# A change to a kernel

A Trainium2 kernel in raw Bass. Each change is traced through the code before it is run; then its result is given, and at the end why.

## The inputs

From the reference program:

~~~python
D_MODEL = 1024
BATCH = 1
SEQ = 256
DEPTH = 2
GRID_W = 64
CTX_LEN = 256
N_MOD = 9
NA_HEADS = 8
HEAD_DIM = 64
NA_WIDTH = NA_HEADS * HEAD_DIM
NA_KH = 8
NA_KW = 16
POOL_GROUPS = 4
POOL_CH = 128
POOL_WIDTH = POOL_GROUPS * POOL_CH
POOL_WINDOWS = (2, 4, 8, 16)
MIX_WIDTH = NA_WIDTH + POOL_WIDTH
IN_WIDTH = 3 * NA_WIDTH + POOL_WIDTH
D_FF = 2816
ROPE_THETA = 10000.0
ROPE_PAIRS = HEAD_DIM // 4
RMS_EPS = 1e-6
NEG_INF = -1e30
N_MIXERS = 2
N_ATTN_LAYERS = (DEPTH + 1) // 2
N_MLSTM_LAYERS = DEPTH // 2
DIL_CONFIGS = ((128, 1), (512, 4), (2048, 16))
N_GROUPS = len(DIL_CONFIGS)
ATTN_HEADS = 8
ATTN_HEAD_DIM = 128
ATTN_WIDTH = ATTN_HEADS * ATTN_HEAD_DIM
ATTN_IN_WIDTH = N_GROUPS * 3 * ATTN_WIDTH
ROT_DIM = ATTN_HEAD_DIM // 4
ROPE_THETA_2 = 500000.0
BLOCK = 128
MLSTM_HEADS = 8
MLSTM_QK_DIM = D_MODEL // 2 // MLSTM_HEADS
MLSTM_V_DIM = D_MODEL // MLSTM_HEADS
QK_WIDTH = MLSTM_HEADS * MLSTM_QK_DIM
MLSTM_CHUNK = 64
CONV_WIDTH = 4
_drawn_inputs = setup_inputs
def setup_inputs(seed=0):
    out = dict(first_inputs(seed))
    for name, value in second_inputs(seed + 1).items():
        if name != "x":
            out[name + "_2"] = value
    return out
def setup_inputs(seed=0):
    import zlib
    import numpy as np
    out = dict(_drawn_inputs(seed))
    spreads = {}
    factors = {'na_rpb': 8.0,
     'attn_norm_2': 2.963,
     'mlstm_conv_b_2': 26.423,
     'mlstm_ig_bias_2': 64.0,
     'mlstm_norm_2': 3.299,
     'mlstm_fg_bias_2': 43.776,
     'mlstm_head_gain_2': 5.546}
    for name, (base, spread) in spreads.items():
        noise = np.random.default_rng([zlib.crc32(name.encode()), seed]).standard_normal(out[name].shape)
        drawn = base * np.exp(spread * noise) if base else spread * noise
        out[name] = jnp.asarray(drawn.astype(out[name].dtype))
    for name, factor in factors.items():
        out[name] = (out[name] * factor).astype(out[name].dtype)
    return out
~~~

## The kernel

This version passes the check below. Parts that the changes do not touch are left out, as marked.

~~~python
from contextlib import ExitStack
import numpy as np
import concourse.bass as bass
from concourse import mybir
F32 = mybir.dt.float32
F32R = mybir.dt.float32r
I32 = mybir.dt.int32
ALU = mybir.AluOpType
ACT = mybir.ActivationFunctionType
AX = mybir.AxisListType.X
D = 1024
DFF = 2816
# ... lines 13 to 38 left out
    def up(self, *names):
        self.n += self.by
        for name in names:
            assert self.table.get(name, self.n) == self.n and (self.known or name not in self.table), (name, self.n)
            self.table[name] = self.n
        return self.sem, self.by
    def at(self, name):
        return self.sem, self.table[name] if self.known else 1
# ... lines 47 to 49 left out
    def wait_ge(self, sem, value):
        if self.had.get(sem.name, 0) < value:
            self.had[sem.name] = value
            self.e.wait_ge(sem, value)
class Dry:
    def then_inc(self, sem, by):
        return self
# ... lines 57 to 60 left out
class Ring:
    def __init__(self):
        self.queue, self.of, self.before = [(b, None) for b in range(NP)], {}, {}
# ... lines 64 to 66 left out
    def full(self, fill):
        self.queue.append((self.of[fill], fill))
class Feed:
# ... lines 70 to 76 left out
        self.next, self.count, self.through = 0, 0, set()
        self.hold, self.until = False, 8
        self.sums, self.picked, self.summed, self.rest = 0, 0, [], []
    def unit(self):
        return self.order[self.count]
# ... lines 82 to 109 left out
    def pick(self):
        l, v, h = self.summed.pop(0)[0]
        if h == 1:
            self.rest.append((l, v, self.count))
# ... lines 114 to 119 left out
    def every(self):
        while self.summed:
            yield self.pick()
# ... lines 123 to 128 stand in the diff
MO_AT = [(), (), (), (), (0,), (1,), (2, 3), (4,), (5,), (6,), (7,), ()]
SIDE = {(0, 0): [(0, 2), (0, 3), (0, 4), (0, 6)], (0, 1): [(1, 0), (1, 1), (1, 2, 1)],
        (1, 0): [(1, 3), (1, 4), (1, 6), (1, 5, 1)]}
def weight_stream(a):
    def kview(w, c0, c1):
        return w[:, c0:c1].rearrange("(k p) n -> p k n", p=128)
    def units_of(step):
        kind = step[0]
        if kind == "mod":
            w = kview(a["w_mod"][step[1]], step[2] * D, step[2] * D + D)
# ... lines 139 to 171 left out
    def push(step, kind, n=None):
        for u in units_of(step)[:n]:
            stream.append(u + (kind, None))
# ... lines 175 to 187 left out
    for l in range(2):
        push_gu(gu1[l, 0], (l, 0))
        for j, u in enumerate(units_of(("out", dn1[l, 0], NF))):
            stream.append(u + ("cut", None))
            if j in (1, 3, 5, 7):
                what = (l, 7, (j - 1) // 4, (j - 1) // 2 % 2)
                stream.append(side_src(*what) + ("side", what))
        push(("mod", l, 5), "plain", 2 if l else None)
        for g in range(4):
            push(("cols", a["w_in"][l], 512 * g), "cut")
        push(("out", a["w_out"][l], 8), "cut")
        push(("mod", l, 8), "plain")
        push_gu(gu1[l, 1], (l, 1))
        push(("out", dn1[l, 1], NF), "cut")
        if l == 0:
# ... lines 203 to 211 stand in the diff
    at["mlstm"] = len(stream)
    mw = a["mlstm_w_in_2"][0]
    push(("cols", mw, 1024), "cut")
    push(("gates", mw), "cut")
    for j in range(4):
        push(("rows", mw, 256 * j), "cut")
    for j in range(1, 4):
        push(("cols", mw, 1024 + 512 * j), "cut")
    push(("out", a["mlstm_w_out_2"][0], 8), "cut")
    push_gu(a["ffn_w_in_2"][1])
    push(("out", a["ffn_w_out_2"][1], NF), "cut")
# ... lines 223 to 231 left out
def build(nc, a, out):
    with ExitStack() as ctx:
# ... lines 234 to 241 left out
        Hhi = sb("Hhi", [128, 8, 512], F32R)
        Hlo = sb("Hlo", [128, 8, 512], F32R)
# ... lines 244 to 257 left out
        T, A, V, G = [Steps(sem(n)) for n in ("matmul_done", "scalar_done", "vector_done", "pool_done")]
# ... lines 259 to 264 left out
        def at(off, *dims):
            n = int(np.prod(dims))
            assert off + n <= AR, (off, n)
            v = arena[:, off:off + n]
            if len(dims) == 2:
                v = v.rearrange("p (a b) -> p a b", a=dims[0])
            elif len(dims) == 3:
                v = v.rearrange("p (a b c) -> p a b c", a=dims[0], b=dims[1])
            return v
# ... lines 274 to 283 left out
        HS = [hs[:, i, :] for i in range(2)]
        TQ = [XN[i][:, 512 * j:512 * j + 512] for j in range(2) for i in range(2)]
        U0 = 6144
        MROW = U0 + 11264
# ... lines 288 to 290 left out
        ACT_AT = U0
        QT, KT, VX, UU = [at(U0 + 2048 * i, 4, 512) for i in range(4)]
        S = [at(U0 + 8192, 512), at(U0 + 8704, 512)]
        PT_AT = U0 + 9216
# ... lines 295 to 298 left out
        ZQ = [S[0], S[1]] + [at(PT_AT + 1024 * i, 512) for i in range(2)]
        SR = [S[0], S[1]] + [XN[i][:, 512 * j:512 * j + 512] for i in range(2) for j in range(2)]
# ... lines 301 to 309 stand in the diff
        XP = [at(U0 + 8192, 260), at(U0 + 8452, 260)]
        CV = [at(U0 + 8712, 256), at(U0 + 8968, 256)]
        DW = [at(U0 + 9992 + 384 * i, 384) for i in range(8)]
# ... lines 313 to 370 left out
        def bk(fill):
            return ps[bank_of.get(fill, 0)]
# ... lines 373 to 379 left out
        def tensor_program(e):
            w, feed, ring = Waits(e), Feed(units, order), Ring()
            def bank(fill):
                b = bank_of[fill] = ring.take(fill)
                if ring.before[fill] is not None:
                    w.wait_ge(*freed(ring.before[fill]))
                return ps[b]
            def mm3(o, L, R, start, stop):
                e.matmul(o, L[0], R[1], start=start, stop=False)
                e.matmul(o, L[1], R[0], start=False, stop=False)
                return e.matmul(o, L[0], R[0], start=False, stop=stop)
            def unit(k, m, ahead=0):
                n = feed.order[feed.count + ahead]
                assert units[n][1:3] == (k, m), (n, units[n][1:3], k, m)
                w.wait_ge(*V.at(("lo", n)))
                v = lambda t: t.rearrange("p (k m) -> p k m", k=k)
                return n, (v(hi_of(n)), v(lo_of(n)))
            def through():
                feed.use()
                for _ in feed.due():
                    pass
            def plain(l, v, h):
                fill = ("row", l, v, h)
                b = bank(fill)
                for u in range(2):
# ... lines 405 to 410 left out
                    if u == 1:
                        i.then_inc(*T.up(("unit", n), fill))
                        ring.full(fill)
                    else:
                        i.then_inc(*T.up(("unit", n)))
# ... lines 416 to 466 left out
            def gate_up(P, N):
                for j in range(NF // 2):
                    fills = [(g, P, j, s) for g in "gu" for s in range(2)]
                    bs = {f: bank(f) for f in fills}
# ... lines 471 to 486 left out
            def out_product(P, nk, left):
                nt = TILES[P]
                bs = {(t, h): bank(("y", P, t, h)) for t in range(nt) for h in range(2)}
                for j in range(nk // 2):
# ... lines 491 to 493 left out
                    for k, tiles in [(k, [t]) for t in range(nt) for k in ks] if last else [(k, range(nt)) for k in ks]:
                        L = left(k)
# ... lines 496 to 514 left out
            def down(P, N):
                def left(k):
                    w.wait_ge(*V.at(("plo", P, k)))
                    if k == 0 and N == 512:
                        return HS[0], HS[1]
                    o = 256 if N == 256 else 0
                    return Hhi[:, k % 8, o:o + N], Hlo[:, k % 8, o:o + N]
                out_product(P, NF, left)
            def from_H(P, off=0):
                out_product(P, 8, lambda k: (Hhi[:, k, off:512], Hlo[:, k, off:512]))
            def project(name, tts, flush):
                bs = {t: bank((*name, t)) for t in tts}
                for u in range(2):
                    n, (hi, lo) = unit(4, 512)
                    for t in tts:
                        for k in range(4):
                            kt = 4 * u + k
                            i = mm3(bs[t], (Hhi[:, kt, 128 * t:128 * t + 128], Hlo[:, kt, 128 * t:128 * t + 128]),
                                    (hi[:, k, :], lo[:, k, :]), kt == 0, kt == 7)
                        if t == tts[-1]:
                            i.then_inc(*T.up((*name, t), ("unit", n))) if u else i.then_inc(*T.up(("unit", n)))
# ... lines 536 to 542 left out
            def mixer(l):
                P, n_items = f"M{l}", 32 if l == 0 else 16
                tts = [[0, 1, 2, 3] if l == 0 or g in (1, 2) else [0, 1] for g in range(4)]
                later = []
                def flush():
                    for g, t in later:
                        b = bank(("tt", l, g, t))
                        w.wait_ge(*(G.at(("z", l, g, t)) if t < 2 else A.at(("z", l, g, t))))
                        for k in range(4):
                            i = e.transpose(b[:, 128 * k:128 * k + 128], ZQ[t][:, 128 * k:128 * k + 128], ident())
                        i.then_inc(*T.up(("tt", l, g, t)))
                        ring.full(("tt", l, g, t))
                    later.clear()
# ... lines 556 to 563 left out
                def scores(n):
                    h, qt = items[n]
                    p0, hp, k0 = 64 * (h % 2), h // 2, 0 if qt < 2 else 256
                    b = bank(("sc", l, n))
                    w.wait_ge(*A.at(("tt", l, 1, tts[1][-1])))
                    e.matmul(b[:, 0:512 - k0], QT[p0:p0 + 64, hp, 128 * qt:128 * qt + 128], KT[p0:p0 + 64, hp, k0:512],
                             start=True, stop=True).then_inc(*T.up(("sc", l, n)))
                    ring.full(("sc", l, n))
                def turns(n):
                    nb = 4 if items[n][1] < 2 else 2
                    b = bank(("pt", l, n))
                    w.wait_ge(*V.at(("p", l, n)))
                    for k in range(nb):
                        i = e.transpose(b[:, 128 * k:128 * k + 128], SR[n % 6][:, 128 * k:128 * k + 128], ident())
                    i.then_inc(*T.up(("pt", l, n)))
                    ring.full(("pt", l, n))
                def values(n):
# ... lines 581 to 587 left out
                    w.wait_ge(*A.at(("pt", l, n)))
# ... lines 589 to 625 left out
            def attention():
                later = []
                def flush():
                    for name in later:
                        t = name[-1]
                        b = bank(("at", *name))
                        w.wait_ge(*V.at(("z3", *name)))
                        for k in range(4):
                            i = e.transpose(b[:, 128 * k:128 * k + 128], XN[t][:, 128 * k:128 * k + 128], ident())
                        i.then_inc(*T.up(("at", *name)))
                        ring.full(("at", *name))
                    later.clear()
                items = [(h, qt) for h in range(4) for qt in range(2)]
                def scores(half, n):
                    h, qt = items[n]
                    N = 128 * (qt + 1)
                    w.wait_ge(*A.at(("at", half, 2, 1, 1)))
                    for gs in ((0, 1, 2),) if qt == 0 else ((0, 1), (2,)):
# ... lines 644 to 656 stand in the diff
                        w.wait_ge(*V.at(("p3", half, n)))
                        for i_, g in enumerate(gs):
                            for k in range(qt + 1):
                                o = 128 * (qt + 1) * i_ + 128 * k
                                c = 128 * (qt + 1) * g + 128 * k
# ... lines 662 to 698 stand in the diff
                    bs = [bank(("vo", j, t)) for t in range(2)]
                    for i, (u, t) in enumerate(order):
                        if u not in got:
                            got[u] = unit(4, 512, u - (feed.count - start))
                        n, (hi, lo) = got[u]
                        for k in range(4):
                            kt = 4 * u + k
                            c = mm3(bs[t], (Hhi[:, kt, 128 * t:128 * t + 128], Hlo[:, kt, 128 * t:128 * t + 128]),
                                    (hi[:, k, :], lo[:, k, :]), kt == 0, kt == 7)
                        names = [("unit", n), ("vo_rows", j, u)] if t else []
# ... lines 709 to 769 left out
                i.then_inc(*T.up("gates", ("unit", n)))
                ring.full("gates")
                through()
                for j in range(4):
                    n, (hi, lo) = unit(8, 256)
                    for s in range(2):
# ... lines 776 to 779 left out
                        if s == 1:
                            i.then_inc(*T.up(("qk", j, s), ("unit", n)))
# ... lines 782 to 813 left out
            def heads_product():
                def left(k):
                    if k == 4:
                        head_turn(1)
                    w.wait_ge(*V.at(("hlo", "HO", 1, k // 4)))
                    return Hhi[:, k, :], Hlo[:, k, :]
# ... lines 820 to 834 left out
            for l in range(2):
# ... lines 836 to 840 left out
                from_H(f"M{l}")
                pre(f"F{l}1")
                gate_up(f"F{l}1", 512 if l == 0 else 256)
# ... lines 844 to 850 stand in the diff
            pre("ML")
            mlstm()
# ... lines 853 to 856 left out
        def scalar_program(e):
            w, feed = Waits(e), Feed(units, order)
            def advance():
                for n in feed.due():
                    if kind_of[n] == "cut":
                        w.wait_ge(*landed(n).at(n))
                        if nth[n] >= CUT:
                            w.wait_ge(*T.at(("unit", cuts[nth[n] - CUT])))
                        e.activation(hi_of(n), slot(n), ACT.Copy).then_inc(*A.up(("hi", n)))
            def through():
                feed.use()
                advance()
# ... lines 869 to 906 left out
            def hi_part(P, i, hb, tq, pos):
                w.wait_ge(*(V if hb == 0 else A).at(("ev", P, i, hb)))
                w.wait_ge(*H_FREE[P])
                e.activation(Hhi[:, 4 * hb:4 * hb + 4, pos:pos + 128], tq.rearrange("p (k t) -> p k t", k=4),
                             ACT.Copy).then_inc(*A.up(("hhi", P, i, hb)))
# ... lines 912 to 954 left out
            def part(P, N, k):
                if k >= NF:
                    return
                hi = HS[0] if k == 0 and N == 512 else Hhi[:, k % 8, 256:512] if N == 256 else Hhi[:, k % 8, 0:N]
# ... lines 959 to 966 left out
                e.activation(hi, at(ACT_AT, NF, N)[:, k, :], ACT.Copy).then_inc(*A.up(("phi", P, k)))
# ... lines 968 to 985 left out
            def out_product(nk, used):
                for j in range(nk // 2):
                    last = j == nk // 2 - 1
                    if not last:
                        used(2 * j)
                        used(2 * j + 1)
                    feed.hold = last
                    through()
            def down(P, N):
                out_product(NF, lambda k: part(P, N, k + 4))
            def project(evac, tts, flush):
                through()
                flush()
                through()
                for t in tts:
                    evac(t)
            def mixer(l):
# ... lines 1003 to 1005 left out
                later = []
                def flush():
                    for g, t in later:
                        f = ("tt", l, g, t)
                        w.wait_ge(*T.at(f))
                        e.activation((QT, KT)[g][:, :, 128 * t:128 * t + 128], bk(f).rearrange("p (k t) -> p k t", k=4),
                                     ACT.Copy, scale=0.125 if g == 0 else 1.0).then_inc(*A.up(f, ("free", f)))
                    later.clear()
                def evac(g, t):
                    f = ("pj", l, g, t)
                    if g < 2 and t >= 2:
                        w.wait_ge(*T.at(f))
                        if g:
                            w.wait_ge(*T.at(("tt", l, 0, t))) if l == 0 else None
                        e.activation(ZQ[t], bk(f), ACT.Copy).then_inc(*A.up(("z", l, g, t), ("free", f)))
                    elif g >= 2:
                        w.wait_ge(*T.at(f))
                        e.activation((VX if g == 2 else UU)[:, t, :], bk(f), ACT.Copy).then_inc(*A.up(f, ("free", f)))
# ... lines 1024 to 1032 left out
                def scores(n):
                    N = 512 if items[n][1] < 2 else 256
                    f, o = ("sc", l, n), item(n)
                    if n >= 6:
                        w.wait_ge(*T.at(("pt", l, n - 6)))
# ... lines 1038 to 1044 left out
                def turns(n):
                    h, qt = items[n]
                    nb = 4 if qt < 2 else 2
                    f, g = ("pt", l, n), n // 2 % 2
                    w.wait_ge(*T.at(f))
                    if n >= 4:
                        w.wait_ge(*T.at(("pvn", l, n - 4 + (1 - qt % 2))))
                    e.activation(PT[g][:, 0:nb, 128 * (qt % 2):128 * (qt % 2) + 128],
                                 bk(f)[:, 0:128 * nb].rearrange("p (k t) -> p k t", k=nb),
                                 ACT.Copy).then_inc(*A.up(f, ("free", f)))
                def values(n):
                    h, qt = items[n]
                    if qt % 2 and h % 2:
                        f, o = ("pv", l, h // 2, qt // 2), 256 * (qt // 2)
                        w.wait_ge(*T.at(f))
                        e.activation(Hhi[:, h // 2, o:o + 256], bk(f)[:, 0:256], ACT.Copy).then_inc(
                            *A.up(("vhi", l, h // 2, qt // 2)))
# ... lines 1062 to 1070 left out
                for g in range(4):
# ... lines 1072 to 1075 left out
                    e.activation(S[q][:, 0:N], bk(f)[:, 0:N], ACT.Copy).then_inc(*A.up(f, ("free", f)))
# ... lines 1077 to 1081 left out
                    e.activation(XN[q][:, 0:N], bk(f)[:, 0:N], ACT.Copy, scale=vec[:, o:o + 1]).then_inc(
                        *A.up(f, ("free", f)))
                    w.wait_ge(*A.at(f))
                    e.activation(Hhi[:, 4 + g, 0:N], XN[q][:, 0:N], ACT.Copy).then_inc(*A.up(("yhi", l, g)))
            def attention():
                later = []
                def flush():
                    for name in later:
# ... lines 1090 to 1096 stand in the diff
                def evac(half, g, t, i):
                    f = ("ap", half, g, t, i)
                    w.wait_ge(*T.at(f))
                    if t < 2:
                        for s, name in z3_free[i]:
                            w.wait_ge(*s.at(name))
# ... lines 1103 to 1122 stand in the diff
                        m = 128 * (qt + 1)
# ... lines 1124 to 1154 stand in the diff
                        if t:
                            through()
                        if u:
                            w.wait_ge(*T.at(("vo", j, t)))
                            e.activation((VM if j < 2 else OG)[:, t, 512 * (j % 2):512 * (j % 2) + 512],
                                         bk(("vo", j, t)), ACT.Copy if j < 2 else ACT.Sigmoid).then_inc(
# ... lines 1161 to 1171 left out
                def turned_scores(h):
# ... lines 1173 to 1175 left out
                    e.activation(ST[h % 2], bk(("mt", h))[:, 0:384], ACT.Copy).then_inc(
# ... lines 1177 to 1184 left out
                def evac(j, s):
# ... lines 1186 to 1191 left out
                    e.activation(XP[s][:, 3:259], bk(f)[:, 0:256], ACT.Copy).then_inc(*A.up(("xp", j, s)))
# ... lines 1193 to 1201 left out
                def head_parts(hb):
# ... lines 1203 to 1211 left out
                    for t in range(2):
                        w.wait_ge(*(A if t else V).at(("ev", "HO", t, hb)))
                        e.activation(Hhi[:, 4 * hb:4 * hb + 4, 128 * t:128 * t + 128],
                                     tq[t].rearrange("p (k t) -> p k t", k=4), ACT.Copy).then_inc(
# ... lines 1216 to 1232 left out
                e.activation(GS[0:16, :], bk("gates")[0:16, 0:256], ACT.Copy).then_inc(
# ... lines 1234 to 1277 left out
            for l in range(2):
# ... lines 1279 to 1288 left out
                out_product(8, lambda k: None)
                post(f"M{l}", TILES[f"M{l}"])
                pre(f"F{l}1")
                gate_up(f"F{l}1", 512 if l == 0 else 256)
                down(f"F{l}1", 512 if l == 0 else 256)
# ... lines 1294 to 1300 stand in the diff
            down("G0", 256)
            post("G0", 2)
            pre("ML")
            mlstm()
            out_product(8, lambda k: None)
# ... lines 1306 to 1310 left out
        def vector_program(e):
# ... lines 1312 to 1316 left out
            def advance():
                for n in feed.due():
                    if kind_of[n] == "cut":
                        w.wait_ge(*A.at(("hi", n)))
                        e.tensor_tensor(lo_of(n), slot(n), hi_of(n).bitcast(F32), ALU.subtract).then_inc(
# ... lines 1322 to 1348 left out
            def through():
                feed.use()
                advance()
# ... lines 1352 to 1357 left out
                e.tensor_tensor(r, bk(f)[0:2, :], bg[0:2, 0, :], ALU.add).then_inc(*V.up(("free", f)))
# ... lines 1359 to 1381 left out
                    e.tensor_tensor(mtmp[:, :, :], pv, bT, ALU.add).then_inc(*V.up(("free", f)))
# ... lines 1383 to 1454 left out
            def lo_part(P, i, hb, tq, pos):
                hi = Hhi[:, 4 * hb:4 * hb + 4, pos:pos + 128]
# ... lines 1457 to 1500 left out
            def part(P, N, k):
# ... lines 1502 to 1504 left out
                hi, lo = Hhi[:, k % 8, o:o + N], Hlo[:, k % 8, o:o + N]
                if k == 0 and N == 512:
                    hi, lo = HS
# ... lines 1508 to 1529 left out
            def out_product(nk, used):
                for j in range(nk // 2):
                    last = j == nk // 2 - 1
                    if not last:
                        used(2 * j)
                        used(2 * j + 1)
                    feed.hold = last
                    through()
            def down(P, N):
                out_product(NF, lambda k: part(P, N, k + 4))
            def project(evac, tts):
                through()
                through()
                for t in tts:
                    evac(t)
            def mixer(l):
                n_items = 32 if l == 0 else 16
                tts = [[0, 1, 2, 3] if l == 0 or g in (1, 2) else [0, 1] for g in range(4)]
                def evac(g, t):
# ... lines 1549 to 1576 left out
                def scores(n):
# ... lines 1578 to 1581 left out
                    if qt < 2:
                        z, i0 = SR[n % 6], 2 if qt == 0 else 0
                        if n >= 6:
                            w.wait_ge(*T.at(("pt", l, n - 6)))
# ... lines 1586 to 1597 left out
                def divide(n):
                    N, o = 512 if items[n][1] < 2 else 256, item(n)
                    z = SR[n % 6][:, 0:N]
                    w.wait_ge(*A.at(("ex", l, n)))
                    e.reciprocal(sm(o + 3), sm(o + 2)).then_inc(*V.up(("rd", l, n)))
                    w.wait_ge(*V.at(("rd", l, n)))
                    e.tensor_scalar(z, z, sm(o + 3), None, ALU.mult).then_inc(*V.up(("p", l, n)))
                def values(n):
                    h, qt = items[n]
                    if qt % 2 and h % 2:
                        f, o = ("pv", l, h // 2, qt // 2), 256 * (qt // 2)
                        w.wait_ge(*A.at(("vhi", l, h // 2, qt // 2)))
                        e.tensor_tensor(Hlo[:, h // 2, o:o + 256], bk(f)[:, 0:256],
                                        Hhi[:, h // 2, o:o + 256].bitcast(F32), ALU.subtract).then_inc(
                            *V.up(("vlo", l, h // 2, qt // 2), ("free", f)))
# ... lines 1613 to 1621 left out
                for g in range(4):
                    w.wait_ge(*A.at(("yhi", l, g)))
                    e.tensor_tensor(Hlo[:, 4 + g, 0:N], XN[g % 2][:, 0:N], Hhi[:, 4 + g, 0:N].bitcast(F32),
                                    ALU.subtract).then_inc(*V.up(("ylo", l, g)))
            def attention():
                def evac(half, g, t, i):
# ... lines 1628 to 1647 left out
                z3_user = [[], []]
                items = [(h, qt) for h in range(4) for qt in range(2)]
# ... lines 1650 to 1658 stand in the diff
                        w.wait_ge(*T.at(f))
                        c, m = 384 * qt + N * gs[0], N * len(gs)
# ... lines 1661 to 1665 left out
                    e.tensor_reduce(sm(o), z, AX, ALU.max).then_inc(*V.up(("mx3", half, n)))
                    w.wait_ge(*V.at(("mx3", half, n)))
# ... lines 1668 to 1696 stand in the diff
                        if t:
                            through()
# ... lines 1699 to 1711 left out
                def gate_end():
# ... lines 1713 to 1717 left out
                    e.tensor_tensor(CO, E, DE, ALU.subtract).then_inc(*V.up("co"))
# ... lines 1719 to 1725 left out
                    e.tensor_tensor(LF, MF, LN, ALU.subtract).then_inc(*V.up("lf"))
# ... lines 1727 to 1743 left out
                    e.tensor_scalar(d[:, 0:128], cs("after"), lf(0), None, ALU.mult).then_inc(*V.up(("r0", h)))
                    e.tensor_scalar(d[:, 128:256], cs("ones"), lf(1), None, ALU.mult).then_inc(*V.up(("r1", h)))
                    e.tensor_scalar(d[:, 256:384], cs("after"), lf(1), None, ALU.mult).then_inc(*V.up(("r2", h)))
# ... lines 1747 to 1813 left out
                def head_parts(hb):
# ... lines 1815 to 1820 left out
                    for t in range(2):
                        hi = Hhi[:, 4 * hb:4 * hb + 4, 128 * t:128 * t + 128]
                        w.wait_ge(*A.at(("hhi", "HO", t, hb)))
                        e.tensor_tensor(Hlo[:, 4 * hb:4 * hb + 4, 128 * t:128 * t + 128], tq[t], hi.bitcast(F32),
                                        ALU.subtract).then_inc(*V.up(("hlo", "HO", t, hb)))
# ... lines 1826 to 1935 left out
            for l in range(2):
# ... lines 1937 to 1944 left out
                out_product(8, lambda k: None)
                post(f"M{l}", TILES[f"M{l}"])
                pre(f"F{l}1")
                gate_up(f"F{l}1", 512 if l == 0 else 256)
                down(f"F{l}1", 512 if l == 0 else 256)
# ... lines 1950 to 1956 stand in the diff
            down("G0", 256)
# ... lines 1958 to 1963 left out
            out_product(8, lambda k: None)
# ... lines 1965 to 1974 left out
        def gpsimd_program(e):
# ... lines 1976 to 2001 left out
            def mixer(l):
                tts = [[0, 1, 2, 3] if l == 0 or g in (1, 2) else [0, 1] for g in range(4)]
                def evac(g):
                    for t in range(2):
                        w.wait_ge(*V.at(("rot", l, g, t)))
                        if g:
                            w.wait_ge(*T.at(("tt", l, 0, t)))
                        e.tensor_tensor(ZQ[t], XN[t][:, 0:512], XN[t][:, 512:1024], ALU.add).then_inc(
                            *G.up(("z", l, g, t)))
# ... lines 2011 to 2063 left out
        def sync_program(e):
            w = Waits(e)
            def fetch(n):
                if n >= FIRST + RAW:
                    p = n - RAW
                    if kind_of[p] == "cut":
                        w.wait_ge(*V.at(("lo", p)))
                    elif kind_of[p] == "side":
                        w.wait_ge(*V.at(("took", p)))
                    else:
                        w.wait_ge(*T.at(("unit", p)))
# ... lines 2075 to 2083 left out
            for n in range(FIRST + RAW, len(units)):
                if n == first_of["att"] + CUT + RAW:
                    o, m = CST["causal"]
                    w.wait_ge(*V.at(("hlo", "AT", 1, 1)))
# ... lines 2088 to 2124 left out
def tables():
# ... lines 2126 to 2143 left out
    def window(n, w):
        q = np.arange(n)
        lo, hi = np.clip(q - w // 2, 0, n), np.clip(q - w // 2 + w, 0, n)
# ... lines 2147 to 2177 left out
def lay_out(inputs):
    x = {k: np.ascontiguousarray(np.asarray(v)) for k, v in inputs.items()}
    def cols(v):
# ... lines 2181 to 2201 left out
~~~

## The check

Each version is built for the chip and then run in the instruction-level simulator with its race detector on. The run must end, and the outputs must be finite and agree with the reference within bounds. A version can fail by a data race, a semaphore race, a deadlock, NaN or inf, wrong values, a read of memory that it has not written, or a refusal by the build. The simulator fills memory that was never written with NaN and refuses most reads of bytes that still belong to an earlier tile. The race detector takes semaphore waits and drains, with what follows from them, as order. Queue order serves between TensorE's matmuls and transposes, except in the row-tile case below; on another engine it does not order a compute instruction's write after an earlier compute instruction's read, whatever the distance. It also counts as data races, when nothing orders them, two engines on one PSUM bank and 32-partition quadrant, reads included; two matmuls from different row tiles of one tiling mode into one bank and quadrant; and two Pool instructions in which different Q7 cores both read or both write the same 16 partitions, the cores being counted from each operand's start partition. A wait on an engine's compute instruction covers its earlier compute instructions. Most reads of SBUF or PSUM bytes last written under another tensor's name are refused, padding included.

## Change 1, to the kernel above

~~~diff
--- before.py
+++ after.py
@@ -123,6 +123,8 @@
         yield from self.finish()
 GATE = {2: (1, True), 5: (3, False), 8: (5, True)}
 PRE_GAIN = {1: 0, 4: 2, 7: 4}
+AT_ORDER = [[(g, t) for g in range(3) for t in range(3)],
+            [(g, t) for g in range(3) for t in range(2)] + [(g, 2) for g in range(3)]]
 DW_AT = [(2, 3), (4, 5), (6, 7), (), (), (), (), (), (), (), (), ()]
 MS_AT = [(), (), (0,), (1, 2), (3,), (4,), (5,), (6,), (7,), (), (), ()]
 MT_AT = [(), (), (), (0,), (1,), (2, 3), (4,), (5,), (6,), (7,), (), ()]
@@ -203,9 +205,8 @@
             push(("mod", 1, 2), "plain", 2)
     at = {"att": len(stream)}
     for h in range(2):
-        for g in range(3):
-            for t in range(3):
-                push(("cols", a["attn_w_in_2"][0], (3 * g + t) * 1024 + 512 * h), "cut")
+        for g, t in AT_ORDER[h]:
+            push(("cols", a["attn_w_in_2"][0], (3 * g + t) * 1024 + 512 * h), "cut")
     push(("out", a["attn_w_out_2"][0], 8), "cut")
     push_gu(a["ffn_w_in_2"][0])
     push(("out", a["ffn_w_out_2"][0], NF), "cut")
@@ -301,9 +302,13 @@
         ANGS = at(MROW + 3072, 192).rearrange("p (a t c) -> p a t c", a=6, t=2)
         rope = cs("rope").rearrange("p (t c d) -> p t c d", t=2, c=2)
         px = cs("pool_x").rearrange("p (g t) -> p g t", g=4)
-        Q3, K3, V3 = at(U0, 12, 256), at(U0 + 3072, 12, 256), at(U0 + 6144, 6, 512)
-        S3 = [at(MROW + 768 * i, 768) for i in range(4)]
-        P3 = [at(1152, 3, 384), at(2304, 3, 384)]
+        Q3 = [[at(U0 + 1024 * g, 4, 256) for g in range(3)],
+              [at(o, 4, 256) for o in (U0 + 9216, U0, U0 + 1024)]]
+        K3 = [[at(U0 + 3072 + 1024 * g, 4, 256) for g in range(3)],
+              [at(o, 4, 256) for o in (U0 + 10240, U0 + 3072, U0 + 4096)]]
+        V3 = [at(U0 + 6144 + 1024 * g, 2, 512) for g in range(3)]
+        S3 = [at(MROW + 768 * i, 768) for i in range(3)]
+        P3 = [at(o, 3, 384) for o in (1152, 2304, MROW + 2304, MROW + 3456)]
         CA = at(0, 1152)
         QK = at(U0, 8, 256)
         VM, OG, HO = at(U0 + 2048, 2, D), at(U0 + 4096, 2, D), at(U0 + 6144, 2, D)
@@ -644,13 +649,13 @@
                         f = ("as", half, n, gs[0])
                         b = bank(f)
                         for i_, g in enumerate(gs):
-                            i = e.matmul(b[:, N * i_:N * i_ + N], Q3[:, 4 * g + h, 128 * qt:128 * qt + 128],
-                                         K3[:, 4 * g + h, 0:N], start=True, stop=True)
+                            i = e.matmul(b[:, N * i_:N * i_ + N], Q3[half][g][:, h, 128 * qt:128 * qt + 128],
+                                         K3[half][g][:, h, 0:N], start=True, stop=True)
                         i.then_inc(*T.up(f))
                         ring.full(f)
                 def turns(half, n):
                     qt = items[n][1]
-                    z = S3[n % 4]
+                    z = S3[n % 3]
                     for gs in ((0, 1, 2),) if qt == 0 else ((0, 1), (2,)):
                         f = ("ar", half, n, gs[0])
                         b = bank(f)
@@ -662,37 +667,64 @@
                                 i = e.transpose(b[:, o:o + 128], z[:, c:c + 128], ident())
                         i.then_inc(*T.up(f))
                         ring.full(f)
-                def values(half, n):
-                    h, qt = items[n]
-                    if qt == 0:
-                        return
-                    pt = P3[n // 2 % 2]
-                    f = ("av", half, n)
+                def values(half, h):
+                    pt, f = P3[h], ("av", half, h)
                     b = bank(f)
-                    w.wait_ge(*A.at(("ar", half, n, 2)))
+                    w.wait_ge(*A.at(("ar", half, 2 * h + 1, 2)))
                     w.wait_ge(*A.at(("v3", half, 2, 1)))
                     for g in range(3):
-                        e.matmul(b[:, 0:256], V3[:, 2 * g, 128 * h:128 * h + 128], pt[:, g, 0:256], start=g == 0,
+                        e.matmul(b[:, 0:256], V3[g][:, 0, 128 * h:128 * h + 128], pt[:, g, 0:256], start=g == 0,
                                  stop=False)
-                        i = e.matmul(b[:, 128:256], V3[:, 2 * g + 1, 128 * h:128 * h + 128], pt[:, g, 256:384],
+                        i = e.matmul(b[:, 128:256], V3[g][:, 1, 128 * h:128 * h + 128], pt[:, g, 256:384],
                                      start=False, stop=g == 2)
                     i.then_inc(*T.up(f))
                     ring.full(f)
+                def step(half, i):
+                    if i < 8:
+                        scores(half, i)
+                    if 0 <= i - 2 < 8:
+                        turns(half, i - 2)
+                    if half == 0 and i >= 5 and i % 2:
+                        values(half, (i - 5) // 2)
+                def project(half, g, t, step):
+                    bs = [bank(("ap", half, g, t, i)) for i in range(2)]
+                    for u in range(2):
+                        n, (hi, lo) = unit(4, 512)
+                        for i in range(2):
+                            for k in range(4):
+                                kt = 4 * u + k
+                                c = mm3(bs[i], (Hhi[:, kt, 128 * i:128 * i + 128], Hlo[:, kt, 128 * i:128 * i + 128]),
+                                        (hi[:, k, :], lo[:, k, :]), kt == 0, kt == 7)
+                            names = [("unit", n)] if i else []
+                            if u:
+                                names.append(("ap", half, g, t, i))
+                                ring.full(("ap", half, g, t, i))
+                            if names:
+                                c.then_inc(*T.up(*names))
+                            if i:
+                                through()
+                            step(2 * u + i)
+                        if u == 0:
+                            flush()
+                    if t < 2:
+                        later.extend((half, g, t, i) for i in range(2))
                 for half in range(2):
-                    for g in range(3):
-                        for t in range(3):
-                            project(("ap", half, g, t), [0, 1], flush)
-                            if t < 2:
-                                later.extend((half, g, t, i) for i in range(2))
-                    flush()
-                    for n in range(len(items) + 4):
-                        if n < len(items):
-                            scores(half, n)
-                        if 0 <= n - 2 < len(items):
-                            turns(half, n - 2)
-                        if 0 <= n - 4 < len(items):
-                            values(half, n - 4)
-                w.wait_ge(*V.at(("o3lo", 1, 7)))
+                    for p, (g, t) in enumerate(AT_ORDER[half]):
+                        if half and p < 3:
+                            project(half, g, t, lambda i: step(0, 4 * p + i))
+                        elif half and p >= 6:
+                            project(half, g, t, lambda i: step(1, 4 * (p - 6) + i))
+                        else:
+                            project(half, g, t, lambda i: None)
+                    if half == 0:
+                        flush()
+                def left(k):
+                    if k == 2:
+                        for h in range(4):
+                            values(1, h)
+                    w.wait_ge(*V.at(("o3lo", k // 4, k % 4)))
+                    return Hhi[:, k, 256:512], Hlo[:, k, 256:512]
+                out_product("AT", 8, left)
             def mlstm():
                 def vo(j, slot, order):
                     start, got = feed.count, {}
@@ -844,7 +876,6 @@
                 down(f"F{l}1", 512 if l == 0 else 256)
             pre("AT")
             attention()
-            from_H("AT", 256)
             pre("G0")
             gate_up("G0", 256)
             down("G0", 256)
@@ -1090,7 +1121,9 @@
                         g, t = name[1:3]
                         i, f = name[3], ("at", *name)
                         w.wait_ge(*T.at(f))
-                        e.activation((Q3, K3)[t][:, 4 * g:4 * g + 4, 128 * i:128 * i + 128],
+                        if name[0] and g:
+                            w.wait_ge(*T.at(("as", 0, 7, 2)))
+                        e.activation((Q3, K3)[t][name[0]][g][:, :, 128 * i:128 * i + 128],
                                      bk(f).rearrange("p (k t) -> p k t", k=4), ACT.Copy,
                                      scale=128.0 ** -0.5 if t == 0 else 1.0).then_inc(*A.up(f, ("free", f)))
                     later.clear()
@@ -1103,20 +1136,21 @@
                         z3_free[i] = [(T, ("at", half, g, t, i))]
                         e.activation(XN[i][:, 0:512], bk(f), ACT.Copy).then_inc(*A.up(f, ("free", f)))
                     else:
-                        e.activation(V3[:, 2 * g + i, :], bk(f), ACT.Copy).then_inc(
-                            *A.up(("v3", half, g, i), ("free", f)))
+                        if half:
+                            w.wait_ge(*T.at(("av", 0, 3)))
+                        e.activation(V3[g][:, i, :], bk(f), ACT.Copy).then_inc(*A.up(("v3", half, g, i), ("free", f)))
                 z3_free = [[(V, ("hlo", "AT", 1, 1))], [(V, ("hlo", "AT", 1, 1))]]
                 items = [(h, qt) for h in range(4) for qt in range(2)]
                 def scores(half, n):
                     o, N = item(n), 384 * (items[n][1] + 1)
-                    z = S3[n % 4][:, 0:N]
+                    z = S3[n % 3][:, 0:N]
                     w.wait_ge(*V.at(("nm3", half, n)))
                     e.activation(z, z, ACT.Exp, bias=sm(o + 1), accum_out=sm(o + 2)).then_inc(*A.up(("ex3", half, n)))
                 def turns(half, n):
-                    qt = items[n][1]
-                    pt = P3[n // 2 % 2]
-                    if (half, n) >= (0, 4):
-                        w.wait_ge(*T.at(("av", half, n // 2 * 2 - 3) if n >= 4 else ("av", 0, n // 2 * 2 + 5)))
+                    h, qt = items[n]
+                    pt = P3[h]
+                    if half:
+                        w.wait_ge(*T.at(("av", 0, h)))
                     for gs in ((0, 1, 2),) if qt == 0 else ((0, 1), (2,)):
                         f = ("ar", half, n, gs[0])
                         w.wait_ge(*T.at(f))
@@ -1124,31 +1158,46 @@
                         o = pt[:, 0:3, 0:128] if qt == 0 else pt[:, gs[0]:gs[0] + len(gs), 128:384]
                         e.activation(o, bk(f)[:, 0:m * len(gs)].rearrange("p (g t) -> p g t", g=len(gs)),
                                      ACT.Copy).then_inc(*A.up(f, ("free", f)))
-                def values(half, n):
-                    h, qt = items[n]
-                    if qt:
-                        f = ("av", half, n)
-                        w.wait_ge(*T.at(f))
-                        e.activation(Hhi[:, 4 * half + h, 256:512], bk(f)[:, 0:256], ACT.Copy).then_inc(
-                            *A.up(("o3hi", half, n)))
+                def values(half, h):
+                    f = ("av", half, h)
+                    w.wait_ge(*T.at(f))
+                    e.activation(Hhi[:, 4 * half + h, 256:512], bk(f)[:, 0:256], ACT.Copy).then_inc(
+                        *A.up(("o3hi", half, h)))
+                def step(half, i):
+                    if i < 8:
+                        scores(half, i)
+                    if 0 <= i - 2 < 8:
+                        turns(half, i - 2)
+                    if half == 0 and i >= 5 and i % 2:
+                        values(half, (i - 5) // 2)
+                def project(half, g, t, step):
+                    for u in range(2):
+                        for i in range(2):
+                            if i:
+                                through()
+                            if u:
+                                evac(half, g, t, i)
+                            step(2 * u + i)
+                        if u == 0:
+                            flush()
+                    if t < 2:
+                        later.extend((half, g, t, i) for i in range(2))
+                w.wait_ge(*T.at(("y", "F11", 1)))
                 for half in range(2):
-                    if half:
-                        w.wait_ge(*T.at(("av", 0, 7)))
-                    else:
-                        w.wait_ge(*T.at(("y", "F11", 1)))
-                    for g in range(3):
-                        for t in range(3):
-                            project(lambda i: evac(half, g, t, i), [0, 1], flush)
-                            if t < 2:
-                                later.extend((half, g, t, i) for i in range(2))
-                    flush()
-                    for n in range(len(items) + 4):
-                        if n < len(items):
-                            scores(half, n)
-                        if 0 <= n - 2 < len(items):
-                            turns(half, n - 2)
-                        if 0 <= n - 4 < len(items):
-                            values(half, n - 4)
+                    for p, (g, t) in enumerate(AT_ORDER[half]):
+                        if half and p < 3:
+                            project(half, g, t, lambda i: step(0, 4 * p + i))
+                        elif half and p >= 6:
+                            project(half, g, t, lambda i: step(1, 4 * (p - 6) + i))
+                        else:
+                            project(half, g, t, lambda i: None)
+                    if half == 0:
+                        flush()
+                def used(k):
+                    if k == 2:
+                        for h in range(4):
+                            values(1, h)
+                out_product(8, used)
             def mlstm():
                 def vo(j, slot, order):
                     for i, (u, t) in enumerate(order):
@@ -1294,7 +1343,6 @@
                 post(f"F{l}1", TILES[f"F{l}1"])
             pre("AT")
             attention()
-            out_product(8, lambda k: None)
             post("AT", 2)
             pre("G0")
             gate_up("G0", 256)
@@ -1650,9 +1698,10 @@
                 def scores(half, n):
                     h, qt = items[n]
                     N, o = 128 * (qt + 1), item(n)
-                    z = S3[n % 4][:, 0:3 * N]
-                    if (half, n) >= (0, 4):
-                        w.wait_ge(*T.at(("ar", half, n - 4, 2 * qt) if n >= 4 else ("ar", 0, n + 4, 2 * qt)))
+                    z = S3[n % 3][:, 0:3 * N]
+                    m = (half, n - 3) if n >= 3 else (0, 6 + n % 3 if n < 2 else 5)
+                    if half or n >= 3:
+                        w.wait_ge(*T.at(("ar", *m, 2 * items[m[1]][1])))
                     w.wait_ge(*LD["ca"].at("ca"))
                     for gs in ((0, 1, 2),) if qt == 0 else ((0, 1), (2,)):
                         f = ("as", half, n, gs[0])
@@ -1668,29 +1717,44 @@
                     e.tensor_scalar(sm(o + 1), sm(o), -1.0, None, ALU.mult).then_inc(*V.up(("nm3", half, n)))
                 def divide(half, n):
                     o, N = item(n), 384 * (items[n][1] + 1)
-                    z = S3[n % 4][:, 0:N]
+                    z = S3[n % 3][:, 0:N]
                     w.wait_ge(*A.at(("ex3", half, n)))
                     e.reciprocal(sm(o + 3), sm(o + 2)).then_inc(*V.up(("rd3", half, n)))
                     w.wait_ge(*V.at(("rd3", half, n)))
                     e.tensor_scalar(z, z, sm(o + 3), None, ALU.mult).then_inc(*V.up(("p3", half, n)))
-                def values(half, n):
-                    h, qt = items[n]
-                    if qt:
-                        f, hh = ("av", half, n), 4 * half + h
-                        w.wait_ge(*A.at(("o3hi", half, n)))
-                        e.tensor_tensor(Hlo[:, hh, 256:512], bk(f)[:, 0:256], Hhi[:, hh, 256:512].bitcast(F32),
-                                        ALU.subtract).then_inc(*V.up(("o3lo", half, n), ("free", f)))
+                def values(half, h):
+                    f, hh = ("av", half, h), 4 * half + h
+                    w.wait_ge(*A.at(("o3hi", half, h)))
+                    e.tensor_tensor(Hlo[:, hh, 256:512], bk(f)[:, 0:256], Hhi[:, hh, 256:512].bitcast(F32),
+                                    ALU.subtract).then_inc(*V.up(("o3lo", half, h), ("free", f)))
+                def step(half, i):
+                    if i < 8:
+                        scores(half, i)
+                    if 0 <= i - 1 < 8:
+                        divide(half, i - 1)
+                    if half == 0 and i >= 5 and i % 2:
+                        values(half, (i - 5) // 2)
+                def project(half, g, t, step):
+                    for u in range(2):
+                        for i in range(2):
+                            if i:
+                                through()
+                            step(2 * u + i)
+                            if u:
+                                evac(half, g, t, i)
                 for half in range(2):
-                    for g in range(3):
-                        for t in range(3):
-                            project(lambda i: evac(half, g, t, i), [0, 1])
-                    for n in range(len(items) + 4):
-                        if n < len(items):
-                            scores(half, n)
-                        if 0 <= n - 1 < len(items):
-                            divide(half, n - 1)
-                        if 0 <= n - 4 < len(items):
-                            values(half, n - 4)
+                    for p, (g, t) in enumerate(AT_ORDER[half]):
+                        if half and p < 3:
+                            project(half, g, t, lambda i: step(0, 4 * p + i))
+                        elif half and p >= 6:
+                            project(half, g, t, lambda i: step(1, 4 * (p - 6) + i))
+                        else:
+                            project(half, g, t, lambda i: None)
+                def used(k):
+                    if k == 2:
+                        for h in range(4):
+                            values(1, h)
+                out_product(8, used)
             def mlstm():
                 def vo(j, slot, order):
                     for i, (u, t) in enumerate(order):
@@ -1950,7 +2014,6 @@
                 post(f"F{l}1", TILES[f"F{l}1"])
             pre("AT")
             attention()
-            out_product(8, lambda k: None)
             post("AT", 2)
             pre("G0")
             gate_up("G0", 256)
~~~

### Trace

1. Hunks in order.
 - `AT_ORDER`: half 0 keeps g-major (g, t). Half 1 runs (0,0),(0,1),(1,0),(1,1),(2,0),(2,1),(0,2),(1,2),(2,2). The weight stream follows it.
 - Arena views: `Q3`/`K3` are split per half, `V3` per g, `S3` goes from 4 to 3 slots, and `P3` from 2 to 4 slots, one per head.
 - Tensor: `scores` and `values` are re-indexed; new `step`, `project` and the half loop; `out_product("AT", ...)` moves inside `attention`, with half 1's `values` in `left(2)`.
 - Scalar: `flush`, `evac`, `turns`, `values`, `step`, `project`, `used`; the wait on `("av", 0, 7)` goes.
 - Vector: slot wait of `scores`, `values`, `step`, `project`, `used`.
 - The three trailing `from_H` / `out_product` calls are removed.

2. Stream order. The stream pushes `(3 * g + t) * 1024 + 512 * h` in `AT_ORDER[h]`, and all three engines walk `AT_ORDER[half]`. Nine positions, two units each, match on every engine. The removed `out_product` calls are replaced by the ones at the end of each `attention`, so the unit count is kept.

3. Arena overlap. U0 = 6144, MROW = 17408.
 - Half 0: Q3 at U0..U0+3072, K3 at U0+3072..U0+6144, V3 at U0+6144..U0+9216.
 - Half 1: Q3[1][0] at U0+9216..10240 and K3[1][0] at U0+10240..11264, which ends at MROW. The g = 1, 2 views reuse U0, U0+1024, U0+3072 and U0+4096.
 - S3 ends at MROW+2304, where P3[2] begins; P3[3] ends at MROW+4608 = 22016.
 - `ANGS` at MROW+3072..3264 lies inside P3[2]. Its users are in left-out lines, as is the value of AR, so this step gives no verdict on either.

4. Does half 1 overwrite live half-0 Q3/K3? The reused views are written in Scalar's `flush` with `if name[0] and g: w.wait_ge(*T.at(("as", 0, 7, 2)))`. Item 7 is the last half-0 score, and a wait on a TensorE instruction covers its earlier ones, so that write is ordered. The g = 0 views use fresh bytes behind the initial wait on `("y", "F11", 1)`. V3 is rewritten only from p = 6, after `T.at(("av", 0, 3))`, the last half-0 reader.

5. S3 with three slots. For n >= 3 Vector waits on the transposes of (half, n-3). For half 1, n = 0, 1, 2 give (0,6), (0,7), (0,5), whose slots are 6%3=0, 7%3=1, 5%3=2. The last field is `2 * items[m[1]][1]`: 0 for qt 0 and 2 for qt 1, which are existing `ar` names. The slot reuse holds.

6. P3 per head. In half 0 each head has its own slot, so no earlier half reads it; in half 1 Scalar waits on `("av", 0, h)` first. `values` on Tensor waits on `("ar", half, 2 * h + 1, 2)`, the later part of the pair, so both qt parts are in.

7. Half-0 steps inside half 1, p = 0, 1, 2, with i = 0..11.
 - First trip, i = 0: Tensor `scores(0, 0)` waits on `A.at(("at", 0, 2, 1, 1))`. In half 0, (2,1) is followed by (2,2), whose `flush()` after u = 0 issues those transposes, long before. Satisfied.
 - Middle, i = 5: `scores(5)`, `turns(3)`, `values(0)`. Vector divided item 3 at step 4, and Scalar evacuated `ar` of item 1 at step 3. Progress.
 - Last, i = 11: `turns(9)` is skipped and `values(3)` needs `ar` of item 7, which Scalar turned at step 9. Progress.

8. Half-1 steps inside half 1. The same question, whether the last turned K3 exists when the first score asks for it, is put for p = 6. Tensor's `scores` carries the printed line `w.wait_ge(*A.at(("at", half, 2, 1, 1)))`, so `step(1, 0)` waits for `("at", 1, 2, 1, 1)`. That name belongs to (g, t) = (2, 1), which in `AT_ORDER[1]` is p = 5. At the end of p = 5, `later.extend((half, g, t, i) for i in range(2))` queues (1,2,1,0) and (1,2,1,1) without issuing them.

9. Who issues them? Only `flush()`. With `if half == 0: flush()`, half 1 has no other flush than the one inside `project`. At p = 6 Tensor runs, for u = 0:
 - i = 0: matmuls, then `step(2 * u + i)` = `step(1, 0)`;
 - i = 1: matmuls, `through()`, `step(1, 1)`;
 - then `if u == 0: flush()`.
 So `scores(1, 0)` stands in the Tensor queue before the transposes `("at", 1, 2, 1, *)`.

10. Following Scalar. Its p = 6, u = 0, i = 0 runs `step(1, 0)`, whose `scores` waits on `V.at(("nm3", 1, 0))`. Its `flush()` also comes after i = 1, and there `w.wait_ge(*T.at(f))` needs Tensor's transpose before `A.up(f, ...)` is incremented. Vector's `scores(1, 0)` waits on `T.at(f)` for `("as", 1, 0, 0)`, which Tensor issues only after its wait.

11. Could the wait be dropped or met some other way? `Waits.wait_ge` skips only if `had` already reaches the value. A's counter rises in Scalar's order, and no earlier Tensor wait can ask for a later Scalar increment than this one and have been met. `A.at` gives the counter value of that activation, and Scalar's increments come in program order; nothing else reaches that value. So the wait is real: Tensor waits on Scalar's evacuation, which waits on Tensor's transposes further down Tensor's own queue. Scalar is already stuck earlier, on Vector's `nm3`, itself waiting on Tensor. The cycle does not depend on the schedule.

12. Half 0 has no such cycle because its scores begin after (2,2) has flushed. In half 1 the (·,2) projections moved to the end, and the scores now begin two steps ahead of the flush of (2,1).

13. Remaining places, briefly. In `out_product`, `left(2)` issues half 1's four `values` before `left(4)` waits on `("o3lo", 1, 0)`; Scalar's and Vector's `used(2)` match. `left(0)` needs `("o3lo", 0, 0)` from step 5. Nothing there precedes p = 6.

14. Weighing. The certain fault is the circular wait at half 1, p = 6: Tensor's `scores(1, 0)` asks for `("at", 1, 2, 1, 1)` before its own `flush()` has issued the transposes behind it. The `ANGS` overlap and the arena limit rest on unseen lines and are only possible. The forecast is that the run stops with Tensor, Scalar and Vector waiting on each other.

Verdict before the run: it deadlocks (chance of passing: 3 in 100).

### Result

The version deadlocked.

~~~text
DeadlockException: Deadlock detected!
simulate(): machine quiescent with 54 timeline(s) still parked — deadlock:
  core 0 I-10195: parked on SemWait { wait: SyncWait { sync_type: semaphore, id: 101, ant_name: Some("scalar_done"), wait_mode: sem_ge_imm, wait_value: Some(819), wait_reg: None }, receive_overhead_ns: 29 }
  core 0 I-17396: parked on SemWait { wait: SyncWait { sync_type: semaphore, id: 100, ant_name: Some("matmul_done"), wait_mode: sem_ge_imm, wait_value: Some(676), wait
~~~

## Trying a fix

Steps 8 to 11 found it: I-10195's scalar_done 819 fits Tensor's wait on `("at", 1, 2, 1, 1)`, and I-17396's matmul_done 676, where the print is cut, likely Vector's on `("as", 1, 0, 0)`. Half 1's steps must start after p = 6's flush; twelve slots hold ten steps.

~~~diff
--- before.py
+++ after.py
@@ -681,5 +681,6 @@
                     ring.full(f)
                 def step(half, i):
-                    if i < 8:
+                    i -= 2 * half
+                    if 0 <= i < 8:
                         scores(half, i)
                     if 0 <= i - 2 < 8:
@@ -1165,5 +1166,6 @@
                         *A.up(("o3hi", half, h)))
                 def step(half, i):
-                    if i < 8:
+                    i -= 2 * half
+                    if 0 <= i < 8:
                         scores(half, i)
                     if 0 <= i - 2 < 8:
@@ -1729,5 +1731,6 @@
                                     ALU.subtract).then_inc(*V.up(("o3lo", half, h), ("free", f)))
                 def step(half, i):
-                    if i < 8:
+                    i -= 2 * half
+                    if 0 <= i < 8:
                         scores(half, i)
                     if 0 <= i - 1 < 8:
~~~

Half 1's first score now follows the flush of (2, 1) on Tensor and Scalar, and Vector shifts alike. Slots -2 and -1 do nothing; slot 9, the last, still holds `turns(1, 7)`, after `divide(1, 7)` in slot 8. Half 0 keeps its numbering. The remaining risk is a fault hidden until now: `ANGS` inside `P3[2]`, or bank reuse in `out_product`, both resting on left-out lines. The order of waits looks sound, so passing is likely. Chance of passing: 83 in 100.

The patched version passed the check.

The run confirms that starting half 1's steps two calls later removes the deadlock; the patched version was not run on a chip. The counts 819 and 676 cannot be recounted here, since lines that increment both semaphores are left out; the semaphore names and the passing run support the reading. The patch cures the fault and adds no wait. It gives up attention work in the first two calls of `p` = 6, and uses the two calls that stood empty at the end of `p` = 8. A `flush()` on Tensor and Scalar after `p` = 5 is another place; no run tested it.

## Why change 1 failed

The rule is the code's: each engine's program issues in order and its waits block, so a wait must not stand ahead of work in the same program that its own signal depends on. Before the change, every half ended its projections with `flush()` before the first `scores`. A chip would hang too: the Trainium skill's page on debugging hangs lists unsatisfiable semaphore waits as a cause.

The trace in hindsight. The forecast was right. Steps 8 to 10 decided it and hold. Step 3 left `ANGS` inside `P3[2]` and the arena limit open, since the users and AR are left out. The patched version keeps both layouts and passed, so neither fails this check.

To carry over. When deferred work is queued and issued later by a flush, and its consumer or the loop around it is moved, check on each engine that the flush comes before the first wait that depends on its result, directly or through another engine.
